# A change to a kernel

A Trainium2 kernel in raw Bass. Each change is traced through the code before it is run; then its result is given, and at the end why.

## The inputs

From the reference program:

~~~python
D_MODEL = 1024
BATCH = 1
SEQ = 512
DEPTH = 2
DEC_BATCH = 8
DEC_SEQ = 1
PAST_LEN = 4096
PAGE_SIZE = 128
N_MIXERS = 2
N_RET_LAYERS = (DEPTH + N_MIXERS - 1) // N_MIXERS
N_GDN_LAYERS = DEPTH // N_MIXERS
RET_HEADS = 4
RET_DK = D_MODEL // RET_HEADS
RET_DV = 2 * RET_DK
RET_IN = 2 * RET_HEADS * RET_DK + 2 * RET_HEADS * RET_DV
RET_CHUNK = 64
ROPE_BASE = 10000.0
GDN_HEADS = 8
GDN_DK = 128
GDN_DV = 128
GDN_QKV = GDN_HEADS * (2 * GDN_DK + GDN_DV)
GDN_IN = GDN_QKV + GDN_HEADS * GDN_DV + 2 * GDN_HEADS
CONV_W = 4
GDN_CHUNK = 64
D_FF = 2816
EPS = 1e-6
kernel_name = 'retention_gdn_macaron_decode_step'
_drawn_inputs = setup_inputs
def setup_inputs(seed: int = 0) -> dict:
    key = jax.random.key(seed)
    ks = jax.random.split(key, 17)
    f32 = jnp.float32
    def nrm(k, shape, scale):
        return jax.random.normal(k, shape, f32) * scale
    x_prompt = nrm(ks[0], (BATCH, SEQ, D_MODEL), 1.0)
    x_sample = nrm(ks[1], (DEC_BATCH, DEC_SEQ, D_MODEL), 1.0)
    state_ret = nrm(ks[2], (N_RET_LAYERS, DEC_BATCH, RET_HEADS, RET_DK, RET_DV), 1.0)
    state_gdn = nrm(ks[3], (N_GDN_LAYERS, DEC_BATCH, GDN_HEADS, GDN_DK, GDN_DV), 0.5)
    state_gdn_conv = nrm(ks[4], (N_GDN_LAYERS, DEC_BATCH, CONV_W - 1, GDN_QKV), 1.0)
    norm_g = 1.0 + nrm(ks[5], (DEPTH, 3, D_MODEL), 0.05)
    ffn_gu = nrm(ks[6], (DEPTH, 2, D_MODEL, 2 * D_FF), D_MODEL ** -0.5)
    ffn_down = nrm(ks[7], (DEPTH, 2, D_FF, D_MODEL), D_FF ** -0.5)
    ret_w_in = nrm(ks[8], (N_RET_LAYERS, D_MODEL, RET_IN), D_MODEL ** -0.5)
    ret_w_out = nrm(ks[9], (N_RET_LAYERS, RET_HEADS * RET_DV, D_MODEL), (RET_HEADS * RET_DV) ** -0.5)
    gdn_w_in = nrm(ks[10], (N_GDN_LAYERS, D_MODEL, GDN_IN), D_MODEL ** -0.5)
    gdn_conv_w = nrm(ks[11], (N_GDN_LAYERS, CONV_W, GDN_QKV), CONV_W ** -0.5)
    gdn_a_log = jnp.log(jax.random.uniform(ks[12], (N_GDN_LAYERS, GDN_HEADS), f32, 1.0, 16.0))
    dt = jnp.exp(jax.random.uniform(ks[13], (N_GDN_LAYERS, GDN_HEADS), f32, math.log(1e-3), math.log(1e-1)))
    gdn_dt_bias = dt + jnp.log(-jnp.expm1(-dt))
    gdn_norm_w = 1.0 + nrm(ks[14], (N_GDN_LAYERS, GDN_DV), 0.05)
    gdn_w_out = nrm(ks[15], (N_GDN_LAYERS, GDN_HEADS * GDN_DV, D_MODEL), (GDN_HEADS * GDN_DV) ** -0.5)
    final_g = 1.0 + nrm(ks[16], (D_MODEL,), 0.05)
    return {'x_prompt': x_prompt, 'x_sample': x_sample, 'state_ret': state_ret, 'state_gdn': state_gdn,
            'state_gdn_conv': state_gdn_conv, 'norm_g': norm_g, 'ffn_gu': ffn_gu, 'ffn_down': ffn_down,
            'ret_w_in': ret_w_in, 'ret_w_out': ret_w_out, 'gdn_w_in': gdn_w_in, 'gdn_conv_w': gdn_conv_w,
            'gdn_a_log': gdn_a_log, 'gdn_dt_bias': gdn_dt_bias, 'gdn_norm_w': gdn_norm_w,
            'gdn_w_out': gdn_w_out, 'final_g': final_g}
def setup_inputs(seed=0):
    import zlib
    import numpy as np
    out = dict(_drawn_inputs(seed))
    spreads = {}
    factors = {'gdn_norm_w': 2.707}
    for name, (base, spread) in spreads.items():
        noise = np.random.default_rng([zlib.crc32(name.encode()), seed]).standard_normal(out[name].shape)
        drawn = base * np.exp(spread * noise) if base else spread * noise
        out[name] = __import__('jax').numpy.asarray(drawn.astype(out[name].dtype))
    for name, factor in factors.items():
        out[name] = (out[name] * factor).astype(out[name].dtype)
    return out
~~~

## The kernel

This version passes the check below. Parts that the changes do not touch are left out, as marked.

~~~python
from contextlib import ExitStack
import concourse.bass as bass
from concourse import mybir
F32 = mybir.dt.float32
F32R = mybir.dt.float32r
ALU = mybir.AluOpType
ACT = mybir.ActivationFunctionType
P = 128
D, SEQ, DEC = 1024, 512, 8
KT = D // P
NTOK = SEQ + DEC
HALF = NTOK // 2
FF = 2816
FT = FF // P
EPS = 1e-6
SLOT = 16 * P
# ... lines 17 to 19 left out
class Steps:
    def __init__(self, names):
        self.names, self.seen = names.split(), 0
    def __call__(self, name, turn):
        return turn * len(self.names) + self.names.index(name) + 1
    def did(self, name):
        assert self.names[self.seen % len(self.names)] == name, (name, self.names[self.seen % len(self.names)])
        self.seen += 1
        return 1
RET_T = Steps("p0 p1 p23 k01 v0 v1 v2 k23 v3 vs o0 o1 o2 o3 s0 s1 n "
              "b0 b1 q0 q1 b2 b3 q2 q3 b4 b5 q4 q5 b6 b7 q6 q7 ns")
RET_V = Steps("q k pt0 pt1 pt23 k01 k23 ro u0 u1 on0 y0 lo0 u2 u3 on1 y1 lo1 u4 u5 on2 y2 lo2 u6 u7 on3 y3 lo3 "
              "os ossq rs osn ys yh yl")
RET_A = Steps("v0 v1 v2 v3 vs o0 sq0 o1 sq1 o2 sq2 o3 sq3 s0 s1 root "
              "g0 g1 silu0 hi0 g2 g3 silu1 hi1 g4 g5 silu2 hi2 g6 g7 silu3 hi3 rs")
RET_P = Steps("sum0 sum1 sum2 sum3")
RET_UNITS, RET_SLOTS = 20, 8
RET_SLOT_DONE = [0, 2, 4, 6, 8, 10, 12, 16, 20]
GH, GG, GC, LV = 8, 4, 4, 6
GDN_SLOTS, GDN_UNITS = 10, 24
GDN_SLOT_DONE = [0, 2, 4, 6, 8, 10, 12, 14, 16, 20, 24]
CONV, TAPS = 3 * D, 4
# ... lines 42 to 47 stand in the diff
        both = (2 * p, 2 * p + 1)
        for group in before:
# ... lines 50 to 53 left out
        for group in late:
            out += [f"{n}.{c}" for c in both for n in group.split()]
# ... lines 56 to 64 stand in the diff
    "r0", " ".join(f"wr{b}" for b in range(4)), " ".join(f"os{b}" for b in range(4)),
    "r1", " ".join(f"wr{b}" for b in range(4, 8)), " ".join(f"os{b}" for b in range(4, 8)),
    each(4, "nn")]))
GDN_V = Steps(" ".join([
    "uz s0", each(12, "ux", "ca", "cb", "cc", "cd"), each(8, "ri", "dq"),
    pairs(["aut", "dd", "kb kd vb", "L", "m0 pt qd"], None, ["a b"], ["W S"], None),
# ... lines 71 to 73 left out
GDN_A = Steps(" ".join([
# ... lines 75 to 77 left out
GDN_P = Steps(" ".join([
# ... lines 79 to 83 left out
        self.kind, self.slots, self.units, self.cols, self.norm, self.index = kind, slots, units, cols, norm, index
# ... lines 85 to 102 left out
    for n, ph in enumerate(phases):
        ph.slot0, ph.unit0, ph.part0 = slot, unit, part
        slot, unit = slot + ph.slots, unit + ph.units
        part += max(ph.slots, ph.units)
        ph.next_cols = phases[n + 1].cols if n + 1 < len(phases) else 0
# ... lines 108 to 118 left out
def build(nc, a, outs):
    with ExitStack() as ctx:
        def sb(name, shape, dt=F32, stack=ctx):
            return stack.enter_context(nc.sbuf_tensor(name, shape, dt))
# ... lines 123 to 125 left out
        xh = sb("xh", [P, KT, NTOK], F32R)
        xl = sb("xl", [P, KT, NTOK], F32R)
        raw = sb("raw", [P, 2, SLOT])
        wh = sb("wh", [P, 2, SLOT], F32R)
        wl = sb("wl", [P, 2, SLOT], F32R)
        ident = sb("ident", [P, P])
        ones = sb("ones", [P, P])
        gains = sb("gains", [P, 56])
# ... lines 134 to 137 left out
        rinv = sb("rinv", [P, NTOK])
        ps = ctx.enter_context(nc.psum_tensor("ps", [P, 8, 512], F32))
        def pair(u):
            return ps[:, 2 * (u % 2):2 * (u % 2) + 2, 0:HALF]
        def halves(ap):
            return ap.rearrange("p (h t) -> p h t", h=2)
# ... lines 144 to 146 left out
        parts_done = sem("parts_done")
# ... lines 148 to 153 left out
        ssq_root = sem("ssq_root")
        ssq_inv = sem("ssq_inv")
# ... lines 156 to 162 left out
        h_high = sem("h_high")
# ... lines 164 to 173 left out
        pre_landed = sem("pre_landed")
        pre_t, pre_v, pre_a = sem("pre_t"), sem("pre_v"), sem("pre_a")
# ... lines 176 to 181 left out
        eps_set = sem("eps_set")
        softplus_ready = sem("softplus_ready")
# ... lines 184 to 192 left out
        def flat(t):
            return t[:].rearrange("p h n -> p (h n)")
# ... lines 195 to 201 left out
        with ExitStack() as st:
# ... lines 203 to 223 left out
            with ExitStack() as scores:
                ktok = sb("ktok", [P, 4, RK], stack=scores)
# ... lines 226 to 231 stand in the diff
            gz = sb("gz", [P, GG, NTOK], stack=st)
# ... lines 233 to 247 stand in the diff
            cdrep = sb("cdrep", [P, 4, GH], stack=st)
            bebcol = sb("bebcol", [P, 4, GH], stack=st)
# ... lines 250 to 261 stand in the diff
                c_out = sb("c_out", [TAIL, 3, GG * P], stack=sc)
            with ExitStack() as sc:
                names = "d1 d2 eb kb kd vb m mt t1 la lb u".split()
                chain = [{n: sb(f"{n}_{x_}", [P, GG, P], stack=sc) for n in names} for x_ in range(2)]
                for ch in chain:
                    ch["dd"], ch["wk"] = ch["u"], ch["lb"]
            with ExitStack() as sc:
                gyh = sb("gyh", [P, GG, NTOK], F32R, stack=sc)
                gyl = sb("gyl", [P, GG, NTOK], F32R, stack=sc)
                gsq = sb("gsq", [P, 2, NTOK], stack=sc)
                grt = sb("grt", [P, 2, NTOK], stack=sc)
                wt = sb("wt", [P, GG, DEC], stack=sc)
                dg = sb("dg", [P, 4, GG, P], stack=sc)
        ut, negup, biglo = (gcon[:, n * P:(n + 1) * P] for n in range(3))
        levels = [gcon[:, (3 + n) * P:(4 + n) * P] for n in range(7)]
        smask = gcon[:, 10 * P:10 * P + DEC]
# ... lines 278 to 283 left out
            hh = sb("hh", [P, FT, NTOK], F32R, stack=st)
# ... lines 285 to 287 left out
        def _(sp):
            sp.dma_start(ident[:], a["c_ident"]).then_inc(consts, 16)
            sp.dma_start(gain_rows[0:48, :], a["norm_g"].rearrange("l n (t p) -> (l n t) p", p=P)).then_inc(consts, 16)
            sp.dma_start(gain_rows[48:56, :], a["final_g"].rearrange("(t p) -> t p", p=P)).then_inc(consts, 16)
            sp.dma_start(xin[:], a["x_prompt"].rearrange("b (c p) d -> p (b c) d", p=P)).then_inc(x_landed, 16)
# ... lines 293 to 295 left out
            def ret_body(ph, h):
# ... lines 297 to 300 left out
                for j in range(RET_SLOTS):
# ... lines 302 to 306 left out
                    else:
                        for t in (0, 2):
                            src = wo[bass.ds(h, 1), :, t:t + 2, (j - 6) * 4 * P:(j - 5) * 4 * P]
# ... lines 310 to 356 left out
        def _(pool):
# ... lines 358 to 372 left out
            def ret_body(ph, h):
# ... lines 374 to 387 left out
                for e in range(4):
# ... lines 389 to 394 left out
                    else:
                        pool.wait_ge(ret_p, RET_P(f"sum{e - 1}", h))
                        nc.gpsimd.tensor_tensor(osum[:], osum[:], osq[:, e % 2, :], ALU.add).then_inc(ret_p, RET_P.did(f"sum{e}"))
# ... lines 398 to 400 left out
                for b in range(DEC):
# ... lines 402 to 405 left out
                    if c >= 0 and c + RING < DEC:
                        pool.wait_ge(s_stored[c], 32 * h + 16)
                        pool.wait_ge(ret_t, RET_T(f"q{c}", h))
# ... lines 409 to 415 stand in the diff
                                 (conv_rows[:], a["gdn_conv_w"][0].rearrange("j (t p) -> (j t) p", p=P)),
                                 (a_log[:], row(a["gdn_a_log"][0], GH)), (dt_b[:], row(a["gdn_dt_bias"][0], GH)),
                                 (norm_w[:], a["gdn_norm_w"].rearrange("o (p n) -> (o p) n", n=1))):
                    pool.dma_start(dst, src).then_inc(pre_landed, 16)
                nc.gpsimd.memset(eps_q[:], EPS * P).then_inc(eps_set, 1)
            def gdn_body(ph, g):
                T, V, A, Q = GDN_T, GDN_V, GDN_A, GDN_P
# ... lines 423 to 433 stand in the diff
                    if g:
                        pool.wait_ge(g_stored[b], 32 * g)
                    pool.dma_start(g_ring[:, b], state(a["state_gdn"], b)).then_inc(g_landed[b], 16)
                pool.wait_ge(gdn_a, A("cse2", g))
# ... lines 438 to 441 left out
                add = lambda o, i0, i1, op: nc.gpsimd.tensor_tensor(o, i0, i1, op)
                for p in range(2):
                    both = [(2 * p + x_, chain[x_]) for x_ in range(2)]
                    for c, ch in both:
# ... lines 446 to 448 left out
                        add(ch["d2"][:], ch["dd"][:], every(negup), ALU.add).then_inc(gdn_p, Q.did(f"n2.{c}"))
                        add(ch["d1"][:], ch["dd"][:], every(biglo), ALU.add).then_inc(gdn_p, Q.did(f"n1.{c}"))
                    for c, ch in both:
                        pool.wait_ge(gdn_a, A(f"d1.{c}", g))
                        add(ch["d1"][:], ch["d1"][:], heads(small[:, 6, c, h0:h0 + GG]), ALU.mult).then_inc(gdn_p, Q.did(f"d1b.{c}"))
                    for c, ch in both:
                        pool.wait_ge(gdn_v, V(f"L.{c}", g))
                        add(ch["la"][:], ch["d1"][:], every(levels[0]), ALU.mult).then_inc(gdn_p, Q.did(f"l0.{c}"))
                    for l in range(1, LV + 1):
                        for c, ch in both:
                            if l == 2:
                                pool.wait_ge(gdn_v, V(f"m0.{c}", g))
                            if l > 2:
                                pool.wait_ge(gdn_t, T(f"t{l - 2}.{c}", g))
                            add(ch["lb" if l % 2 else "la"][:], ch["d1"][:], every(levels[l]), ALU.mult).then_inc(gdn_p, Q.did(f"l{l}.{c}"))
                    for c, ch in both:
                        pool.wait_ge(gdn_v, V("s0" if c == 0 else f"S.{c - 1}", g))
                        add(gs2[:], gs[:], heads(cdrep[:, c, h0:h0 + GG]), ALU.mult).then_inc(gdn_p, Q.did(f"s2.{c}"))
                pool.wait_ge(gdn_v, V("S.3", g))
                pool.dma_start(outs[3][0, 0, h0:h0 + GG].rearrange("h p e -> p h e"), gs[:]).then_inc(gs_stored, 16)
                for b in range(DEC):
                    r_, hf = b % RING, b // RING
                    pool.wait_ge(g_landed[r_], 32 * g + 16 * hf + 16)
                    pool.wait_ge(gdn_t, T(f"r{hf}", g))
                    add(g_ring[:, r_], g_ring[:, r_], heads(eab[:, 0, h0:h0 + GG, b]), ALU.mult).then_inc(gdn_p, Q.did(f"se{b}"))
                    if b % RING == RING - 1:
# ... lines 475 to 477 left out
                        for q in range(b - RING + 1, b + 1):
                            if hf == 0:
                                pool.wait_ge(g_stored[q], 32 * g + 16)
                                pool.wait_ge(gdn_t, T(f"os{q}", g))
                                pool.dma_start(g_ring[:, q], state(a["state_gdn"], q + RING)).then_inc(g_landed[q], 16)
            gdn = [ph for ph in phases if ph.kind == "gdn"][0]
# ... lines 484 to 490 stand in the diff
                    for b in range(RING):
                        pool.wait_ge(g_stored[b], 64)
# ... lines 493 to 498 stand in the diff
                    pool.dma_start(sinr[:], a["c_sin"]).then_inc(ret_consts, 16)
# ... lines 500 to 502 left out
                    sum_squares(ph.norm)
# ... lines 504 to 507 left out
        def _(pe):
            pe.wait_ge(consts, 48)
            nc.tensor.transpose(ps[:, 7, 0:56], gain_rows[:, :], ident[0:56, 0:56]).then_inc(gains_turned, 1)
            pe.wait_ge(x_landed, 32)
            for t in range(KT):
# ... lines 513 to 517 left out
                nc.tensor.transpose(ps[:, b + 1, 0:DEC], xin_s[:, t * P:(t + 1) * P],
                                    ident[0:DEC, 0:DEC]).then_inc(parts_done, 1)
# ... lines 520 to 529 left out
            def norm_sum(m):
                pe.wait_ge(x_ssq, KT * (m + 1))
                if m == 0:
                    pe.wait_ge(ones_set, 2)
                    pe.wait_ge(gains_ready, 1)
                for h in range(2):
                    m_ = nc.tensor.matmul(ps[:, 6 + h, 0:HALF], ones[:], ssq[:, h * HALF:(h + 1) * HALF],
                                          start=True, stop=True)
                m_.then_inc(ssq_sum, 1)
            def ret_body(ph, h):
# ... lines 540 to 629 left out
                for n in range(KT):
# ... lines 631 to 634 left out
                    m_.then_inc(parts_done, 1)
            def in_products(q, s, paired, g):
                for t in range(KT):
                    c = 2 * P * t
                    cols = slice(c + g, c + 2 * P, 2) if paired else slice(c + g * P, c + (g + 1) * P)
                    hi_w, lo_w = wh[:, s, cols], wl[:, s, cols]
                    for n, (w_, v) in enumerate(((hi_w, xh), (hi_w, xl), (lo_w, xh))):
                        for h in range(2):
                            m_ = nc.tensor.matmul(ps[:, 2 * q + h, 0:HALF], w_, v[:, t, h * HALF:(h + 1) * HALF],
                                                  start=t == 0 and n == 0, stop=t == KT - 1 and n == 2)
                return m_
# ... lines 646 to 673 stand in the diff
                def v(name):
                    pe.wait_ge(gdn_v, V(name, g))
                def act_(name):
                    pe.wait_ge(gdn_a, A(name, g))
                def did(m_, name):
                    m_.then_inc(gdn_t, T.did(name))
                def turn(n):
# ... lines 681 to 683 left out
                    did(nc.tensor.transpose(ps[0:TAIL, 7, (n % 4) * P:(n % 4 + 1) * P], uu[:, n % 2, SEQ:U_LEN], ident[:]), f"cs{n}")
                def lengths(n):
                    act_(f"sq{n}")
                    if n >= 2:
# ... lines 688 to 697 stand in the diff
                for n in range(12):
                    m_ = nc.tensor.transpose(ps[:, 6, n * 24:(n + 1) * 24], c_in[:, n // 4, (n % 4) * P:(n % 4 + 1) * P], ident[0:24, 0:24])
                did(m_, "ct")
                for n in range(16):
                    if n % 2 == 0:
# ... lines 703 to 708 stand in the diff
                        lengths(2 * (n - 12))
                        lengths(2 * (n - 12) + 1)
                v("dq7")
                act_("si11")
                pe.wait_ge(acc_free, ph.unit0 + GDN_UNITS * g + 16)
                for p in range(2):
# ... lines 715 to 718 left out
                    for c, bb, ch in both:
                        at_ = slice(c * P, (c + 1) * P)
# ... lines 721 to 729 left out
                    for c, bb, ch in both:
                        at_ = slice(c * P, (c + 1) * P)
# ... lines 732 to 870 left out
        def _(act):
# ... lines 872 to 883 left out
            def root_of(m):
                act.wait_ge(ssq_sum, m + 1)
                nc.scalar.activation(halves(rinv[:]), ps[:, 6:8, 0:HALF], ACT.Sqrt, scale=1.0 / D,
                                     bias=eps[:, 0:1]).then_inc(ssq_root, 1)
# ... lines 888 to 892 left out
            def ret_body(ph, h, last):
# ... lines 894 to 917 left out
                for t in range(2):
                    act.wait_ge(ret_t, RET_T(f"s{t}", h))
                    nc.scalar.activation(s_out[:, t, :], ps[:, 4 + t, :], ACT.Copy).then_inc(ret_a, RET_A.did(f"s{t}"))
# ... lines 921 to 924 left out
                for g in range(4):
# ... lines 926 to 932 left out
                    nc.scalar.activation(yh[:, g, 0:SEQ], ro[:, g, :], ACT.Copy).then_inc(ret_a, RET_A.did(f"hi{g}"))
# ... lines 934 to 938 left out
                for n in range(KT):
                    if n == 3:
                        split_next(7)
# ... lines 942 to 960 stand in the diff
                    cols = ph.next_cols if last and j == GDN_SLOTS - 1 else ph.cols
                    split(ph, ph.slot0 + GDN_SLOTS * g + j + 1, (j + 1) % 2, cols, ph.part0 + GDN_UNITS * g + GDN_SLOT_DONE[j])
                def t_(name):
                    act.wait_ge(gdn_t, T(name, g))
                def v(name):
                    act.wait_ge(gdn_v, V(name, g))
                for n in range(12):
                    if n % 2 == 0:
                        split_next(n // 2)
                    dst = (gq, gk, gv)[n // 4]
# ... lines 971 to 976 stand in the diff
                        if g and y_ == 0:
                            act.wait_ge(c_stored, 144 * g)
                        nc.scalar.activation(c_out[:, y_, :], ps[0:TAIL, 7, :], ACT.Copy).then_inc(gdn_a, A.did(f"cse{y_}"))
                act.wait_ge(eps_set, 1)
                for n in range(8):
                    if n in (0, 4):
                        split_next(6 + n // 4)
                    src = (gq, gk)[n // 4]
                    if n == 0:
                        act.wait_ge(x_ssq, KT * ph.norm)
                        act.wait_ge(gdn_a, A("si11", g))
                    else:
                        act.wait_ge(gdn_a, A(f"rt{n - 1}", g))
                    if n >= 2:
                        t_(f"ln{n - 2}")
                    nc.scalar.activation(sq[:, n % 2, :], src[:, n % 4, :], ACT.Square).then_inc(gdn_a, A.did(f"sq{n}"))
# ... lines 993 to 995 left out
                    f_, e_ = (float(P), eps_q) if n < 4 else (1.0, eps)
                    b_ = 4 + 2 * (n % 2)
                    nc.scalar.activation(halves(cv[:, n % 2, 0:NTOK]), ps[:, b_:b_ + 2, 0:HALF], ACT.Sqrt, scale=f_, bias=e_[:, 0:1])\
                        .then_inc(gdn_a, A.did(f"rt{n}"))
                split_next(8)
                for p in range(2):
                    both = [(2 * p + x_, 4 * x_, chain[x_]) for x_ in range(2)]
                    def copy(dst, bank, name, f_=ACT.Copy):
                        nc.scalar.activation(dst, by_head(bank), f_).then_inc(gdn_a, A.did(name))
# ... lines 1005 to 1015 left out
                    for l in range(1, LV + 1):
# ... lines 1017 to 1023 left out
                        for c, bb, ch in both:
                            t_(f"t{l}.{c}")
                            nc.scalar.activation(blocks(flat(ch["t1"]), l, 1), packed(bb + 3, l), ACT.Copy).then_inc(gdn_a, A.did(f"t{l}.{c}"))
# ... lines 1027 to 1031 left out
                    for c, bb, ch in both:
                        t_(f"o.{c}")
                        nc.scalar.activation(gq[:, :, c * P:(c + 1) * P], by_head(bb + 1), ACT.Copy).then_inc(gdn_a, A.did(f"oc.{c}"))
                act.wait_ge(acc_free, ph.unit0 + GDN_UNITS * g + 16)
                nc.scalar.activation(gz[:], gz[:], ACT.Silu).then_inc(gdn_a, A.did("sz"))
                v("oz")
                for h in range(GG):
                    if h >= 2:
                        t_(f"nn{h - 2}")
                    act.wait_ge(gdn_a, A("oc.3", g) if h == 0 else A(f"nrt{h - 1}", g))
                    nc.scalar.activation(gsq[:, h % 2, :], gq[:, h, :], ACT.Square).then_inc(gdn_a, A.did(f"nsq{h}"))
# ... lines 1043 to 1045 left out
                    nc.scalar.activation(halves(grt[:, h % 2, :]), ps[:, 2 * h:2 * h + 2, 0:HALF], ACT.Sqrt, scale=1.0 / P, bias=eps[:, 0:1])\
                        .then_inc(gdn_a, A.did(f"nrt{h}"))
                for h in range(GG):
                    v(f"yz{h}")
                    nc.scalar.activation(gyh[:, h, :], gq[:, h, :], ACT.Copy).then_inc(gdn_a, A.did(f"hi{h}"))
                for n in range(KT):
                    if n == 3:
                        split_next(9)
                    if last:
                        act.wait_ge(acc_free, ph.unit0 + GDN_UNITS * g + 16 + n + 1)
# ... lines 1056 to 1062 stand in the diff
                    ret_body(ph, 0, False)
                    with act.Fori(1, RH - 1) as h:
                        ret_body(ph, h, False)
                    ret_body(ph, RH - 1, True)
                if ph.kind == "gate_up":
                    def body(i, last):
                        for s in range(2):
# ... lines 1070 to 1080 left out
                            nc.scalar.activation(hh[:, j, :], up[:], ACT.Copy).then_inc(h_high, 1)
# ... lines 1082 to 1101 left out
        def _(dve):
# ... lines 1103 to 1121 left out
            def ret_body(ph, h, last):
# ... lines 1123 to 1131 left out
                V, A, T = RET_V, RET_A, RET_T
# ... lines 1133 to 1176 left out
                for g in range(4):
# ... lines 1178 to 1189 left out
                    dve.wait_ge(ret_a, A(f"silu{g}", h))
                    dve.wait_ge(ret_v, V(f"on{g}", h))
                    nc.vector.tensor_tensor(ro[:, g, :], ro[:, g, :], rg[:, g, 0:SEQ], ALU.mult).then_inc(ret_v, V.did(f"y{g}"))
                    dve.wait_ge(ret_a, A(f"hi{g}", h))
# ... lines 1194 to 1197 left out
                dve.wait_ge(ret_t, T("q7", h))
# ... lines 1199 to 1201 left out
                dve.wait_ge(ret_a, A("rs", h))
                nc.vector.reciprocal(rinv_s[:], rinv_s[:]).then_inc(ret_v, V.did("rs"))
# ... lines 1204 to 1211 left out
                nc.vector.tensor_tensor(yl[:, :, SEQ:NTOK], o_s[:], yh[:, :, SEQ:NTOK].bitcast(F32), ALU.subtract)\
                    .then_inc(ret_v, V.did("yl"))
                for n in range(KT):
                    arrived(12 + n)
                    xt = halves(x[:, n, :])
                    nc.vector.tensor_tensor(xt, pair(n), xt, ALU.add).then_inc(acc_free, 1)
                    if n == 3:
# ... lines 1219 to 1285 stand in the diff
                def split_next(j):
                    cols = ph.next_cols if last and j == GDN_SLOTS - 1 else ph.cols
                    split(ph, ph.slot0 + GDN_SLOTS * g + j + 1, (j + 1) % 2, cols)
                def t_(name):
                    dve.wait_ge(gdn_t, T(name, g))
                def v(name):
                    dve.wait_ge(gdn_v, V(name, g))
                def act_(name):
                    dve.wait_ge(gdn_a, A(name, g))
                def did(m_, name):
                    m_.then_inc(gdn_v, V.did(name))
                if g:
                    dve.wait_ge(parts_done, ph.part0 + GDN_UNITS * g)
# ... lines 1299 to 1303 left out
                for n in range(12):
                    if n % 2 == 0:
                        split_next(n // 2)
                    dve.wait_ge(parts_done, ph.part0 + GDN_UNITS * g + n + 1)
# ... lines 1308 to 1317 left out
                    did(nc.vector.tensor_copy(r_[:, 3 + SEQ:U_LEN].rearrange("p (b j) -> p b j", j=TAPS)[:, :, 0:3],
                                              ps[:, 6, n * 24:(n + 1) * 24].rearrange("p (b j) -> p b j", j=3)), f"ux{n}")
                    v(f"ux{n}")
                    w_ = lambda j: conv_w[:, j, (n // 4) * GH + h0 + n % 4:(n // 4) * GH + h0 + n % 4 + 1]
                    c_ = cv[:, n % 2, :]
                    if n >= 2:
                        act_(f"si{n - 2}")
                    did(nc.vector.tensor_scalar(c_, r_[:, 0:C_LEN], w_(0), None, ALU.mult), f"ca{n}")
# ... lines 1326 to 1331 stand in the diff
                    dve.wait_ge(parts_done, ph.part0 + GDN_UNITS * g + 12 + n + 1)
                    nc.vector.tensor_tensor(halves(gz[:, n, :]), pair(n), halves(rinv[:]), ALU.mult).then_inc(acc_free, 1)
                    for m in (2 * n, 2 * n + 1):
                        act_(f"rt{m}")
                        dst = (gq, gk)[m // 4][:, m % 4, :]
                        did(nc.vector.reciprocal(cv[:, m % 2, 0:NTOK], cv[:, m % 2, 0:NTOK]), f"ri{m}")
# ... lines 1338 to 1392 left out
                for hf in range(2):
                    mine = slice(4 * hf, 4 * hf + 4)
                    t_(f"r{hf}")
                    w_ = wt[:, :, mine]
# ... lines 1397 to 1565 left out
~~~

## The check

Each version is built for the chip and then run in the instruction-level simulator with its race detector on. The run must end, and the outputs must be finite and agree with the reference within bounds. A version can fail by a data race, a semaphore race, a deadlock, NaN or inf, wrong values, a read of memory that it has not written, or a refusal by the build. The simulator fills memory that was never written with NaN and refuses most reads of bytes that still belong to an earlier tile. The race detector takes semaphore waits and drains, with what follows from them, as order. Queue order serves between TensorE's matmuls and transposes, except in the row-tile case below; on another engine it does not order a compute instruction's write after an earlier compute instruction's read, whatever the distance. It also counts as data races, when nothing orders them, two engines on one PSUM bank and 32-partition quadrant, reads included; two matmuls from different row tiles of one tiling mode into one bank and quadrant; and two Pool instructions in which different Q7 cores both read or both write the same 16 partitions, the cores being counted from each operand's start partition. A wait on an engine's compute instruction covers its earlier compute instructions. Most reads of SBUF or PSUM bytes last written under another tensor's name are refused, padding included.

## Change 1, to the kernel above

~~~diff
--- before.py
+++ after.py
@@ -42,6 +42,8 @@
 U_LEN = TAPS - 1 + SEQ + TAPS * DEC
 C_LEN = U_LEN - (TAPS - 1)
 TAIL = U_LEN - SEQ
+FFN_WORDS = (2 + 2 * FT) * NTOK
+GDN_WORDS = 24560
 def pairs(before, early, level, late, turn):
     out = []
     for p in range(2):
@@ -56,9 +58,9 @@
     return " ".join(out)
 def each(n, *names):
     return " ".join(f"{m}{i}" for i in range(n) for m in names)
-PRE_T = Steps("cw ba rc bcol blast smp")
-PRE_V = Steps("wl cw rc ba y m d di z w p0 p1 p2 p3 p4 p5 p6 l r sp a bcol cdl kd beb sma smb eab")
-PRE_A = Steps("wh e na beta ebc cd kd ea")
+PRE_T = Steps("cw ba tb bcol blast smp")
+PRE_V = Steps("wg cw bf ba y m d di z w p0 p1 p2 p3 p4 p5 p6 l r sp a bcol cdl kd beb sma smb eab")
+PRE_A = Steps("e na beta ebc cd kd ea")
 GDN_T = Steps(" ".join([
     "ct", each(12, "cs"), each(8, "ln"),
     pairs(["br kt vt kk", "qk mt"], None, ["t", "a b"], ["u wk", "w o s"], None),
@@ -226,6 +228,16 @@
                 pt = sb("pt", [P, 1280], stack=scores)
             yl = sb("yl", [P, 4, NTOK], F32R, stack=st)
         with ExitStack() as st:
+            with ExitStack() as sc:
+                sb("gdn_below", [P, GDN_WORDS], stack=sc)
+                gcon = sb("gcon", [P, 3 * P + 7 * P + DEC], stack=sc)
+                a_log = sb("a_log", [P, GH], stack=sc)
+                dt_b = sb("dt_b", [P, GH], stack=sc)
+                norm_w = sb("norm_w", [P, 1], stack=sc)
+            with ExitStack() as sc:
+                sb("ffn_below", [P, FFN_WORDS], stack=sc)
+                wba = sb("wba", [P, KT, 2 * GH], stack=sc)
+                conv_rows = sb("conv_rows", [TAPS * 3 * GH, P], stack=sc)
             gq = sb("gq", [P, GG, NTOK], stack=st)
             gk = sb("gk", [P, GG, NTOK], stack=st)
             gv = sb("gv", [P, GG, NTOK], stack=st)
@@ -233,15 +245,10 @@
             gs = sb("gs", [P, GG, P], stack=st)
             gs2 = sb("gs2", [P, GG, P], stack=st)
             g_ring = sb("g_ring", [P, RING, GG, P], stack=st)
-            gcon = sb("gcon", [P, 3 * P + 7 * P + DEC], stack=st)
-            a_log = sb("a_log", [P, GH], stack=st)
-            dt_b = sb("dt_b", [P, GH], stack=st)
-            norm_w = sb("norm_w", [P, 1], stack=st)
             conv_w = sb("conv_w", [P, TAPS, 3 * GH], stack=st)
             eps_q = sb("eps_q", [P, 1], stack=st)
             small = sb("small", [P, 7, 5, GH], stack=st)
             ba = sb("ba", [P, 5, 2 * GH], stack=st)
-            r_col = sb("r_col", [P, 5], stack=st)
             bcol = sb("bcol", [P, 4, GH], stack=st)
             ebcol = sb("ebcol", [P, 4, GH], stack=st)
             kdcol = sb("kdcol", [P, 4, GH], stack=st)
@@ -250,12 +257,7 @@
             sm = sb("sm", [P, 2, GH, DEC], stack=st)
             eab = sb("eab", [P, 2, GH, DEC], stack=st)
             with ExitStack() as sc:
-                wba = sb("wba", [P, KT, 16], stack=sc)
-                wbah = sb("wbah", [P, KT, 16], F32R, stack=sc)
-                wbal = sb("wbal", [P, KT, 16], F32R, stack=sc)
-                conv_rows = sb("conv_rows", [TAPS * 3 * GH, P], stack=sc)
-            with ExitStack() as sc:
-                gpad = sb("gpad", [P, 1024], stack=sc)
+                ba_rows = sb("ba_rows", [2 * GH, NTOK], stack=sc)
                 uu = sb("uu", [P, 2, U_LEN], stack=sc)
                 cv = sb("cv", [P, 2, C_LEN], stack=sc)
                 c_in = sb("c_in", [DEC * 3, 3, GG * P], stack=sc)
@@ -409,7 +411,6 @@
                         pool.sem_inc(pool_held, 1)
                         pool.dma_start(s_ring[:, c], state(ret_in, c + RING)).then_inc(s_landed[c], 16)
             def gdn_consts():
-                pool.wait_ge(parts_done, gdn.part0)
                 def row(src, n):
                     return src.rearrange("(o n) -> o n", o=1).broadcast_to([P, n])
                 for dst, src in ((gcon[:], a["c_gdn"]), (wba[:], a["gdn_w_in"][0].rearrange("(t p) n -> p t n", p=P)[:, :, 4 * D:4 * D + 16]),
@@ -423,11 +424,7 @@
                 h0 = g * GG
                 def state(dram, b):
                     return dram[0, b, h0:h0 + GG].rearrange("h p e -> p h e")
-                if g == 0:
-                    pool.wait_ge(pre_v, PRE_V("wl", 0))
-                    pool.wait_ge(pre_t, PRE_T("ba", 0))
-                else:
-                    pool.wait_ge(parts_done, ph.part0 + GDN_UNITS * g)
+                pool.wait_ge(parts_done, ph.part0 + GDN_UNITS * g)
                 c_src = a["state_gdn_conv"][0].rearrange("b j (y n) -> (b j) y n", y=3)[:, :, h0 * P:(h0 + GG) * P]
                 pool.dma_start(c_in[:], c_src).then_inc(c_landed, 16)
                 for b in range(RING):
@@ -484,7 +481,6 @@
             sum_squares(0)
             for ph in phases:
                 if ph.kind == "gdn":
-                    gdn_consts()
                     for g in range(2):
                         gdn_body(ph, g)
                     sum_squares(ph.norm)
@@ -493,6 +489,8 @@
                     pool.wait_ge(gs_stored, 32)
                 if ph.kind == "down":
                     sum_squares(ph.norm)
+                    if ph.index == 1:
+                        gdn_consts()
                 if ph.kind == "ret":
                     pool.dma_start(sel[:], a["c_sel"]).then_inc(ret_consts, 16)
                     pool.dma_start(cosr[:], a["c_cos"]).then_inc(ret_consts, 16)
@@ -646,28 +644,28 @@
             def gdn_pre(ph):
                 pe.wait_ge(pre_landed, 96)
                 nc.tensor.transpose(ps[:, 4, 0:96], conv_rows[:, :], ident[0:96, 0:96]).then_inc(pre_t, PRE_T.did("cw"))
-                pe.wait_ge(pre_v, PRE_V("wl", 0))
+                norm_sum(ph.norm - 1)
                 pe.wait_ge(pre_v, PRE_V("cw", 0))
-                starts = [0, P, 2 * P, 3 * P, NTOK - P]
-                for n, c in enumerate(starts):
+                for h in range(2):
                     for t in range(KT):
-                        for q, (v, w_) in enumerate(((xh, wbah), (xl, wbah), (xh, wbal))):
-                            m_ = nc.tensor.matmul(ps[:, 5, n * 16:(n + 1) * 16], v[:, t, c:c + P], w_[:, t, :],
-                                                  start=t == 0 and q == 0, stop=t == KT - 1 and q == 2)
+                        m_ = nc.tensor.matmul(ps[0:2 * GH, 4 + h, 0:HALF], wba[:, t, :], x[:, t, h * HALF:(h + 1) * HALF],
+                                              start=t == 0, stop=t == KT - 1)
                 m_.then_inc(pre_t, PRE_T.did("ba"))
-                norm_sum(ph.norm - 1)
-                pe.wait_ge(ssq_inv, ph.norm)
-                for n, c in enumerate(starts):
-                    m_ = nc.tensor.matmul(ps[:, 4, 128 + n:129 + n], rinv[:, c:c + P], ident[:, 0:1], start=True, stop=True)
-                m_.then_inc(pre_t, PRE_T.did("rc"))
-                pe.wait_ge(pre_v, PRE_V("a", 0))
-                a_tok = small[:, 5, 0:4, :].rearrange("p c h -> p (c h)")
-                nc.tensor.matmul(ps[:, 5, 128:160], ut, a_tok, start=True, stop=True).then_inc(pre_t, PRE_T.did("bcol"))
-                nc.tensor.matmul(ps[:, 5, 160:192], ones[:], a_tok, start=True, stop=True).then_inc(pre_t, PRE_T.did("blast"))
-                pe.wait_ge(pre_v, PRE_V("smb", 0))
-                nc.tensor.matmul(ps[:, 4, 256:384], ones[:], sm[:].rearrange("p a h b -> p (a h b)"), start=True, stop=True)\
-                    .then_inc(pre_t, PRE_T.did("smp"))
-                pe.wait_ge(pre_v, PRE_V("eab", 0))
+            def gdn_pre_after(n):
+                if n == 0:
+                    pe.wait_ge(pre_v, PRE_V("bf", 0))
+                    for c, at_ in enumerate((0, P, 2 * P, 3 * P, NTOK - P)):
+                        m_ = nc.tensor.transpose(ps[:, 5, c * 16:(c + 1) * 16], ba_rows[:, at_:at_ + P], ident[0:2 * GH, 0:2 * GH])
+                    m_.then_inc(pre_t, PRE_T.did("tb"))
+                if n == 4:
+                    pe.wait_ge(pre_v, PRE_V("a", 0))
+                    a_tok = small[:, 5, 0:4, :].rearrange("p c h -> p (c h)")
+                    nc.tensor.matmul(ps[:, 5, 128:160], ut, a_tok, start=True, stop=True).then_inc(pre_t, PRE_T.did("bcol"))
+                    nc.tensor.matmul(ps[:, 5, 160:192], ones[:], a_tok, start=True, stop=True).then_inc(pre_t, PRE_T.did("blast"))
+                if n == 8:
+                    pe.wait_ge(pre_v, PRE_V("smb", 0))
+                    nc.tensor.matmul(ps[:, 4, 256:384], ones[:], sm[:].rearrange("p a h b -> p (a h b)"), start=True, stop=True)\
+                        .then_inc(pre_t, PRE_T.did("smp"))
             def gdn_body(ph, g):
                 T, V, A, Q = GDN_T, GDN_V, GDN_A, GDN_P
                 h0 = g * GG
@@ -688,10 +686,13 @@
                         act_(f"rt{n - 2}")
                     if n == 0:
                         act_("cse2")
+                        pe.wait_ge(pre_v, PRE_V("eab", 0))
                     for h in range(2):
                         m_ = nc.tensor.matmul(ps[:, 4 + 2 * (n % 2) + h, 0:HALF], ones[:], sq[:, n % 2, h * HALF:(h + 1) * HALF],
                                               start=True, stop=True)
                     did(m_, f"ln{n}")
+                if g == 0:
+                    pe.wait_ge(ssq_root, ph.norm)
                 pe.wait_ge(c_landed, 16 * (g + 1))
                 if g:
                     pe.wait_ge(gdn_a, A("nrt3", g - 1))
@@ -703,6 +704,8 @@
                         pe.wait_ge(w_low, ph.slot0 + GDN_SLOTS * g + n // 2 + 1)
                     pe.wait_ge(acc_free, ph.unit0 + GDN_UNITS * g + n - 1)
                     in_products(n % 2, (n // 2) % 2, False, n % 2).then_inc(parts_done, 1)
+                    if g == 0:
+                        gdn_pre_after(n)
                     if 1 <= n <= 12:
                         turn(n - 1)
                     if n >= 12:
@@ -942,19 +945,18 @@
                     if last:
                         act.wait_ge(acc_free, ph.unit0 + RET_UNITS * h + 12 + n + 1)
                         scaled(ph.norm, n, n % 2, False)
-            def gdn_pre(ph):
-                act.wait_ge(pre_landed, 96)
-                nc.scalar.activation(wbah[:], wba[:], ACT.Copy).then_inc(pre_a, PRE_A.did("wh"))
-                root_of(ph.norm - 1)
-                act.wait_ge(pre_v, PRE_V("m", 0))
-                nc.scalar.activation(small[:, 1], small[:, 1], ACT.Exp).then_inc(pre_a, PRE_A.did("e"))
-                nc.scalar.activation(a_log[:], a_log[:], ACT.Exp).then_inc(pre_a, PRE_A.did("na"))
-                nc.scalar.activation(small[:, 6], ba[:, :, 0:GH], ACT.Sigmoid).then_inc(pre_a, PRE_A.did("beta"))
-                act.wait_ge(pre_v, PRE_V("kd", 0))
-                nc.scalar.activation(ebcol[:], bcol[:], ACT.Exp).then_inc(pre_a, PRE_A.did("ebc"))
-                nc.scalar.activation(cdrep[:], cdrep[:], ACT.Exp).then_inc(pre_a, PRE_A.did("cd"))
-                nc.scalar.activation(kdcol[:], kdcol[:], ACT.Exp).then_inc(pre_a, PRE_A.did("kd"))
-                nc.scalar.activation(small[:, 4, 4, :], small[:, 5, 4, :], ACT.Exp).then_inc(pre_a, PRE_A.did("ea"))
+            def gdn_pre_after(n):
+                if n == 1:
+                    act.wait_ge(pre_v, PRE_V("m", 0))
+                    nc.scalar.activation(small[:, 1], small[:, 1], ACT.Exp).then_inc(pre_a, PRE_A.did("e"))
+                    nc.scalar.activation(a_log[:], a_log[:], ACT.Exp).then_inc(pre_a, PRE_A.did("na"))
+                    nc.scalar.activation(small[:, 6], ba[:, :, 0:GH], ACT.Sigmoid).then_inc(pre_a, PRE_A.did("beta"))
+                if n == 5:
+                    act.wait_ge(pre_v, PRE_V("kd", 0))
+                    nc.scalar.activation(ebcol[:], bcol[:], ACT.Exp).then_inc(pre_a, PRE_A.did("ebc"))
+                    nc.scalar.activation(cdrep[:], cdrep[:], ACT.Exp).then_inc(pre_a, PRE_A.did("cd"))
+                    nc.scalar.activation(kdcol[:], kdcol[:], ACT.Exp).then_inc(pre_a, PRE_A.did("kd"))
+                    nc.scalar.activation(small[:, 4, 4, :], small[:, 5, 4, :], ACT.Exp).then_inc(pre_a, PRE_A.did("ea"))
             def gdn_body(ph, g, last):
                 T, V, A, Q = GDN_T, GDN_V, GDN_A, GDN_P
                 def split_next(j):
@@ -971,6 +973,8 @@
                     v(f"cd{n}")
                     nc.scalar.activation(dst[:, n % 4, 0:SEQ], cv[:, n % 2, 0:SEQ], ACT.Silu)
                     nc.scalar.activation(dst[:, n % 4, SEQ:NTOK], cv[:, n % 2, SEQ + 3:C_LEN:TAPS], ACT.Silu).then_inc(gdn_a, A.did(f"si{n}"))
+                    if g == 0:
+                        gdn_pre_after(n)
                     if n in (4, 8, 11):
                         y_ = min(n // 4 - 1, 2) if n < 11 else 2
                         t_(f"cs{4 * y_ + 3}")
@@ -1056,7 +1060,7 @@
                         scaled(ph.norm, n, n % 2, False)
             for ph in phases:
                 if ph.kind == "gdn":
-                    gdn_pre(ph)
+                    root_of(ph.norm - 1)
                     for g in range(2):
                         gdn_body(ph, g, g == 1)
                 if ph.kind == "ret":
@@ -1219,67 +1223,77 @@
                         split_next(7)
                     if last:
                         scaled_low(ph.norm, n)
+            def pre_did(m_, name):
+                m_.then_inc(pre_v, PRE_V.did(name))
+            def pre_own(name):
+                dve.wait_ge(pre_v, PRE_V(name, 0))
             def gdn_pre(ph):
-                V, A, T = PRE_V, PRE_A, PRE_T
-                def did(m_, name):
-                    m_.then_inc(pre_v, V.did(name))
-                def v(name):
-                    dve.wait_ge(pre_v, V(name, 0))
-                dve.wait_ge(pre_a, A("wh", 0))
-                did(nc.vector.tensor_tensor(wbal[:], wba[:], wbah[:].bitcast(F32), ALU.subtract), "wl")
-                dve.wait_ge(pre_t, T("cw", 0))
-                did(nc.vector.tensor_copy(conv_w[:].rearrange("p j t -> p (j t)"), ps[:, 4, 0:96]), "cw")
+                dve.wait_ge(pre_landed, 96)
+                own = gains[:, KT * (ph.norm - 1):KT * ph.norm].rearrange("p (t o) -> p t o", o=1)
+                pre_did(nc.vector.tensor_tensor(wba[:], wba[:], own.broadcast_to([P, KT, 2 * GH]), ALU.mult), "wg")
+                dve.wait_ge(pre_t, PRE_T("cw", 0))
+                pre_did(nc.vector.tensor_copy(conv_w[:].rearrange("p j t -> p (j t)"), ps[:, 4, 0:96]), "cw")
                 dve.wait_ge(ssq_root, ph.norm)
                 nc.vector.reciprocal(rinv[:], rinv[:]).then_inc(ssq_inv, 1)
-                dve.wait_ge(pre_t, T("rc", 0))
-                did(nc.vector.tensor_copy(r_col[:], ps[:, 4, 128:133]), "rc")
-                v("rc")
-                did(nc.vector.tensor_tensor(ba[:], ps[:, 5, 0:80].rearrange("p (c n) -> p c n", c=5),
-                                            r_col[:].rearrange("p (c o) -> p c o", o=1).broadcast_to([P, 5, 16]), ALU.mult), "ba")
-                v("ba")
+                dve.wait_ge(ssq_inv, ph.norm)
+                dve.wait_ge(pre_t, PRE_T("ba", 0))
+                pre_did(nc.vector.tensor_tensor(halves(ba_rows[:]), ps[0:2 * GH, 4:6, 0:HALF], halves(rinv[0:2 * GH, :]), ALU.mult), "bf")
+            def gdn_pre_after(n):
+                did, v = pre_did, pre_own
                 each_block = lambda t: t[:].rearrange("p (o h) -> p o h", o=1).broadcast_to([P, 5, GH])
-                y_, e_, z_, w_, p_, a_ = (small[:, n] for n in range(6))
-                did(nc.vector.tensor_tensor(y_, ba[:, :, GH:2 * GH], each_block(dt_b), ALU.add), "y")
-                v("y")
-                did(nc.vector.scalar_tensor_tensor(e_, y_, -1.0, y_, ALU.mult, ALU.min), "m")
-                dve.wait_ge(pre_a, A("e", 0))
-                did(nc.vector.tensor_scalar(w_, e_, 2.0, None, ALU.add), "d")
-                v("d")
-                did(nc.vector.reciprocal(w_, w_), "di")
-                v("di")
-                did(nc.vector.tensor_tensor(z_, e_, w_, ALU.mult), "z")
-                v("z")
-                did(nc.vector.tensor_tensor(w_, z_, z_, ALU.mult), "w")
-                v("w")
-                did(nc.vector.tensor_scalar(p_, w_, 1.0 / 17, None, ALU.mult), "p0")
-                for n in range(1, 7):
-                    v(f"p{n - 1}")
-                    did(nc.vector.scalar_tensor_tensor(p_, p_, 1.0 / (17 - 2 * n), w_, ALU.add, ALU.mult), f"p{n}")
-                v("p6")
-                did(nc.vector.scalar_tensor_tensor(p_, p_, 1.0 / 3, w_, ALU.add, ALU.mult), "l")
-                v("l")
-                did(nc.vector.scalar_tensor_tensor(p_, p_, 1.0, z_, ALU.add, ALU.mult), "r")
-                v("r")
-                did(nc.vector.tensor_scalar(y_, y_, 0.0, None, ALU.max), "sp")
-                v("sp")
-                nc.vector.scalar_tensor_tensor(e_, p_, 2.0, y_, ALU.mult, ALU.add).then_inc(softplus_ready, 1)
-                dve.wait_ge(softplus_ready, 1)
-                dve.wait_ge(pre_a, A("na", 0))
-                did(nc.vector.scalar_tensor_tensor(a_, e_, -1.0, each_block(a_log), ALU.mult, ALU.mult), "a")
-                dve.wait_ge(pre_t, T("blast", 0))
-                did(nc.vector.tensor_copy(flat(bcol), ps[:, 5, 128:160]), "bcol")
-                v("bcol")
-                did(nc.vector.tensor_copy(flat(cdrep), ps[:, 5, 160:192]), "cdl")
-                v("cdl")
-                did(nc.vector.tensor_tensor(kdcol[:], cdrep[:], bcol[:], ALU.subtract), "kd")
-                dve.wait_ge(pre_a, A("ea", 0))
-                did(nc.vector.tensor_tensor(bebcol[:], ebcol[:], small[:, 6, 0:4, :], ALU.mult), "beb")
-                for n, src, name in ((0, small[:, 4, 4, :], "sma"), (1, small[:, 6, 4, :], "smb")):
-                    did(nc.vector.tensor_tensor(sm[:, n], src.rearrange("p (h o) -> p h o", o=1).broadcast_to([P, GH, DEC]),
-                                                smask.rearrange("p (o b) -> p o b", o=1).broadcast_to([P, GH, DEC]), ALU.mult), name)
-                dve.wait_ge(pre_t, T("smp", 0))
-                did(nc.vector.tensor_copy(eab[:].rearrange("p a h b -> p (a h b)"), ps[:, 4, 256:384]), "eab")
-                v("eab")
+                y_, e_, z_, w_, p_, a_ = (small[:, i] for i in range(6))
+                if n == 0:
+                    dve.wait_ge(pre_t, PRE_T("tb", 0))
+                    did(nc.vector.tensor_copy(ba[:].rearrange("p c n -> p (c n)"), ps[:, 5, 0:80]), "ba")
+                    v("ba")
+                    did(nc.vector.tensor_tensor(y_, ba[:, :, GH:2 * GH], each_block(dt_b), ALU.add), "y")
+                    v("y")
+                    did(nc.vector.scalar_tensor_tensor(e_, y_, -1.0, y_, ALU.mult, ALU.min), "m")
+                if n == 1:
+                    dve.wait_ge(pre_a, PRE_A("e", 0))
+                    did(nc.vector.tensor_scalar(w_, e_, 2.0, None, ALU.add), "d")
+                    v("d")
+                    did(nc.vector.reciprocal(w_, w_), "di")
+                    v("di")
+                    did(nc.vector.tensor_tensor(z_, e_, w_, ALU.mult), "z")
+                    v("z")
+                    did(nc.vector.tensor_tensor(w_, z_, z_, ALU.mult), "w")
+                    v("w")
+                    did(nc.vector.tensor_scalar(p_, w_, 1.0 / 17, None, ALU.mult), "p0")
+                if n == 2:
+                    for i in range(1, 7):
+                        v(f"p{i - 1}")
+                        did(nc.vector.scalar_tensor_tensor(p_, p_, 1.0 / (17 - 2 * i), w_, ALU.add, ALU.mult), f"p{i}")
+                if n == 3:
+                    v("p6")
+                    did(nc.vector.scalar_tensor_tensor(p_, p_, 1.0 / 3, w_, ALU.add, ALU.mult), "l")
+                    v("l")
+                    did(nc.vector.scalar_tensor_tensor(p_, p_, 1.0, z_, ALU.add, ALU.mult), "r")
+                    v("r")
+                    did(nc.vector.tensor_scalar(y_, y_, 0.0, None, ALU.max), "sp")
+                    v("sp")
+                    nc.vector.scalar_tensor_tensor(e_, p_, 2.0, y_, ALU.mult, ALU.add).then_inc(softplus_ready, 1)
+                    dve.wait_ge(softplus_ready, 1)
+                    dve.wait_ge(pre_a, PRE_A("na", 0))
+                    did(nc.vector.scalar_tensor_tensor(a_, e_, -1.0, each_block(a_log), ALU.mult, ALU.mult), "a")
+                if n == 5:
+                    dve.wait_ge(pre_t, PRE_T("blast", 0))
+                    tok = lambda t: t[:].rearrange("p c h -> p (c h)")
+                    did(nc.vector.tensor_copy(tok(bcol), ps[:, 5, 128:160]), "bcol")
+                    v("bcol")
+                    did(nc.vector.tensor_copy(tok(cdrep), ps[:, 5, 160:192]), "cdl")
+                    v("cdl")
+                    did(nc.vector.tensor_tensor(kdcol[:], cdrep[:], bcol[:], ALU.subtract), "kd")
+                if n == 7:
+                    dve.wait_ge(pre_a, PRE_A("ea", 0))
+                    did(nc.vector.tensor_tensor(bebcol[:], ebcol[:], small[:, 6, 0:4, :], ALU.mult), "beb")
+                    for i, src, name in ((0, small[:, 4, 4, :], "sma"), (1, small[:, 6, 4, :], "smb")):
+                        did(nc.vector.tensor_tensor(sm[:, i], src.rearrange("p (h o) -> p h o", o=1).broadcast_to([P, GH, DEC]),
+                                                    smask.rearrange("p (o b) -> p o b", o=1).broadcast_to([P, GH, DEC]), ALU.mult), name)
+                if n == 9:
+                    dve.wait_ge(pre_t, PRE_T("smp", 0))
+                    did(nc.vector.tensor_copy(eab[:].rearrange("p a h b -> p (a h b)"), ps[:, 4, 256:384]), "eab")
+                    v("eab")
             def gdn_body(ph, g, last):
                 T, V, A, Q = GDN_T, GDN_V, GDN_A, GDN_P
                 h0 = g * GG
@@ -1326,6 +1340,8 @@
                     for j, name in ((1, "cb"), (2, "cc"), (3, "cd")):
                         v(f"{('ca', 'cb', 'cc')[j - 1]}{n}")
                         did(nc.vector.scalar_tensor_tensor(c_, r_[:, j:j + C_LEN], w_(j), c_, ALU.mult, ALU.add), f"{name}{n}")
+                    if g == 0:
+                        gdn_pre_after(n)
                 for n in range(4):
                     if n % 2 == 0:
                         split_next(6 + n // 2)
~~~

### Trace

1. Hunks in order.
- Constants: `FFN_WORDS = (2 + 2 * FT) * NTOK`, `GDN_WORDS = 24560`.
- Step lists `PRE_T`, `PRE_V`, `PRE_A` are rewritten.
- SBUF: `gcon`, `a_log`, `dt_b`, `norm_w` move above `gdn_below`; `wba`, `conv_rows` move above `ffn_below`; `r_col`, `wbah`, `wbal`, `gpad` go; `ba_rows` comes.
- Pool: `gdn_consts` loses its `parts_done` wait and moves to the `down` phase with `ph.index == 1`; the g = 0 wait of `gdn_body` becomes `parts_done`.
- PE: the beta/alpha product becomes fp32 `wba` by `x` in banks 4 and 5; the rest is spread over in-product trips.
- ACT and DVE: the preamble is spread likewise.

2. Step order. PE emits cw, ba, then tb (n = 0), bcol and blast (n = 4), smp (n = 8), which is `PRE_T`. DVE emits wg, cw, bf; ba y m; d di z w p0; p1 to p6; l r sp a; bcol cdl kd; beb sma smb; eab, which is `PRE_V`. ACT emits e na beta, then ebc cd kd ea. The `did` assertions hold.

3. Can the spread preamble deadlock? PE at n = 4 waits for "a", which DVE gives at n = 3. That needs unit 3 and "na", which ACT gives at n = 1 after "m" from DVE n = 0. PE's turn(3) comes after this wait, but ACT asks for `cs3` only at its own n = 4. PE at n = 8 waits for "smb" from DVE n = 7, which needs "ea" from ACT n = 5, which needs "kd" from DVE n = 5, which needs "blast" from PE n = 4. DVE at n = 9 needs "smp" from PE n = 8. No cycle appears in the printed waits.

4. Banks. "cw" is read from bank 4 before PE passes `PRE_V("cw", 0)` and writes `ps[0:2 * GH, 4 + h, 0:HALF]`. DVE reads banks 4 and 5 for "bf", and PE waits for "bf" before "tb". Bank 5 columns 128 to 191 are written after "a", hence after DVE read columns 0 to 79. `lengths(0)` now waits for "eab" before bank 4 is reused. "ct" goes into bank 6 only after `ssq_root`, so ACT has finished with banks 6 and 7. The new operands are legal: fp32 matmul from SBUF, output at partition 0, 260 columns, within one bank.

5. Ordering of the moved reads. DVE waits `pre_landed` 96 (six DMAs of 16) before scaling `wba`; PE's "cw" wait covers "wg". `x` is complete by the `x_ssq` wait in `norm_sum`. `conv_w` is used by DVE after `PRE_T("ba", 0)`, and PE had waited for "cw" before that. ACT reads `a_log` after "m", which follows DVE's `pre_landed` wait. These close.

6. Layout, in words from the base of the GDN scope. `gq`, `gk`, `gv`, `gz` take 4 x 2080 = 8320; `gs` and `gs2` take 1024; `g_ring` takes 4 x 512 = 2048 (RING is 4, since `hf` has two values for 8 slots). `conv_w` starts at 11392, is 96 long, and `eps_q` starts at 11488. With `small` 280, `ba` 80, five columns of 32, `sm` and `eab` 256, and `eps_q` padded to 8, the scope reaches 12272. The chain of 24 x 512 = 12288 ends it at 24560, which is `GDN_WORDS`. So `gcon` and its neighbours lie above all GDN data. `FFN_WORDS` is 46 x 520 = 23920; `wba` and `conv_rows` lie at 23920 to 24175, above FFN data and below `gcon`. The six DMA destinations therefore survive an FFN.

7. Is everything that `gdn_consts` writes protected that way? Its last line is untouched: `nc.gpsimd.memset(eps_q[:], EPS * P).then_inc(eps_set, 1)`. `eps_q` still stands as `eps_q = sb("eps_q", [P, 1], stack=st)`, at word 11488, inside [0, 23920), the FFN area that `ffn_below` stands for. `hh` alone is 22 x 520 = 11440 words; if it comes first, word 11488 is column 48 of the following low half's tile 0. The exact FFN order is left out, but the total puts the word in FFN data.

8. Does an FFN run between the memset and its use? The model has two layers with three norms each: FFN, mixer, FFN. Counted over the four FFNs, index 1 is the one after retention, and index 2 stands before the GDN phase. The phase list is left out, but reserving `ffn_below` serves only if an FFN runs while these constants are held; a per-layer index would call `gdn_consts` twice and make the counts disagree.

9. What orders the memset with the writes of FFN 2? On Pool it is issued after `sum_squares(ph.norm)` and the six `dma_start` calls. FFN 2's hidden tiles follow `norm_sum`, whose wait `pe.wait_ge(x_ssq, KT * (m + 1))` is met by the increments of `sum_squares`, all earlier on Pool than the memset. A wait covers earlier instructions, not a later one. `eps_set` is waited for only by ACT in `gdn_body`, `act.wait_ge(eps_set, 1)`, after FFN 2. In the printed Pool loop no other increment follows before FFN 2 has written its hidden tiles. Thus the Pool memset and the engine write of the FFN tile touch the same bytes with no order between them. The Trainium skill's architecture page states that engines run in parallel and synchronize only through semaphores.

10. Were FFN 1's reads also exposed? Pool's sum of squares follows the final `x`, which follows the down products, so those reads are ordered. The race is with the next FFN's writes.

11. What follows if the race went unreported? The FFN tile overwrites `eps_q` under another name, and ACT's `bias=e_[:, 0:1]` with `eps_q` at rt0 would read bytes last written by that tensor, which is refused. That lies later, in the GDN phase.

12. `c_in`, `g_ring`, `uu` and `ba_rows` overlap FFN tiles too, but they are written after `parts_done` reaches `ph.part0` or after PE's "ba", so the down products are over. These close.

13. Ranking. The unordered pair on `eps_q` (Pool memset against the FFN 2 hidden-tile write) exists on every schedule and is met first. The stale read of `eps_q` comes after it. The forecast is a data race, with the read of overwritten bytes as the alternative.

Verdict before the run: it fails with a data race (chance of passing: 8 in 100).

### Result

The version failed with a data race.

~~~text
RaceCondition: Single-core race (core 0)
WRITE(hh) without proper synchronization with prior op WRITE(eps_q) which is Pool instruction #137, but this WRITE is only synchronized with Pool instructions through #130.
Prior Instruction I-971 :  PL Memset out=[dt.float32@eps_q_set:[[1, 128], [1, 1]]] mode=Const constant=956708797  update:S[eps_set]++1
Current Instruction I-12907 : ACT Activation out=[dt.float32r@hh_set+10400:[[11440, 128], [1, 520]]] in=[dt.float32@up_set:[[520, 128], [1, 520]], 0, 1, 0] func=ActivationFunctionType.Copy  update:S[h_high]++1
~~~

## Trying a fix

Step 9 found it: `WRITE(eps_q)`, Pool #137, is the memset in the moved `gdn_consts`; ACT's `WRITE(hh)`, synchronized through Pool #130, is FFN 2's. The memset must follow FFN 2's down products, so it goes behind `gdn_body`'s `parts_done` wait; the six DMA destinations stay protected.

~~~diff
--- before.py
+++ after.py
@@ -419,5 +419,4 @@
                                  (norm_w[:], a["gdn_norm_w"].rearrange("o (p n) -> (o p) n", n=1))):
                     pool.dma_start(dst, src).then_inc(pre_landed, 16)
-                nc.gpsimd.memset(eps_q[:], EPS * P).then_inc(eps_set, 1)
             def gdn_body(ph, g):
                 T, V, A, Q = GDN_T, GDN_V, GDN_A, GDN_P
@@ -426,4 +425,6 @@
                     return dram[0, b, h0:h0 + GG].rearrange("h p e -> p h e")
                 pool.wait_ge(parts_done, ph.part0 + GDN_UNITS * g)
+                if g == 0:
+                    nc.gpsimd.memset(eps_q[:], EPS * P).then_inc(eps_set, 1)
                 c_src = a["state_gdn_conv"][0].rearrange("b j (y n) -> (b j) y n", y=3)[:, :, h0 * P:(h0 + GG) * P]
                 pool.dma_start(c_in[:], c_src).then_inc(c_landed, 16)
~~~

The down products consume every `hh` tile, so the `parts_done` wait likely orders the memset after all FFN 2 accesses. `eps_set` still rises once, and ACT waits for it before `rt0`; Pool needs nothing from ACT's later work first, so no cycle arises. No space changes. The remaining risk is a second fault in the spread preamble or the new layout, which the run had not reached. Chance of passing: 75 in 100.

The patched version passed the check.

The pass confirms that no reported fault remained behind the memset race; the patched version was not run on a chip. The patch cures the fault by restoring the old order, and gives up only the early memset. "The memset must follow FFN 2's down products" is too strong: `eps_q` could instead be declared beside `norm_w`, beyond `GDN_WORDS`. That `parts_done` covers those products rests on left-out lines.

## Why change 1 failed

Bytes that two buffers share need an order between one buffer's writes and the other's accesses, as step 9 draws from the skill's architecture page; a semaphore helps only where the later access waits on it, directly or through another engine's waits. Before the change `pool.wait_ge(parts_done, gdn.part0)` and the call at the head of the gdn phase protected the memset.

Outside the simulator the harm depends on which write lands last (not run): if the `hh` write does, `eps_q` holds FFN data when it serves as Sqrt's bias; if the memset does, an `hh` element is overwritten, which is harmful unless the FFN has already read it.

The trace in hindsight. The forecast was right. Steps 7 and 9 decided it.

Step 7's "column 48 of the following low half's tile 0" was given only for the case that `hh` comes first. That case does not hold: the message puts the clash at `hh_set+10400`, and 10400 = 20 × 520 is tile 20 of `hh`. Two 520-word buffers ahead of `hh` would fit: 11488 − 1040 − 10400 = 48.

Step 8 rested on the left-out phase list; the reported later `hh` write settles that an FFN follows the memset. Step 11's overwritten read of `eps_q` was never reached. The patched version does not have it, since its memset comes after that FFN. The sums of step 6 recount correctly to 12272 and 24560.

To carry over. When a block of setup writes is moved ahead of a phase that reuses the same memory, list every destination the block writes, memsets as well as DMAs, and check that each lies outside that phase's buffers or is ordered after the phase's reads and writes of those bytes.
